# A change to a kernel

A Trainium2 kernel in raw Bass. Each change is traced through the code before it is run; then its result is given, and at the end why.

## The inputs

From the reference program:

~~~python
D_MODEL = 1024
BATCH = 1
SEQ = 1024
DEPTH = 2
N_A_LAYERS = DEPTH // 2
N_B_LAYERS = DEPTH - N_A_LAYERS
CONV_WIDTH = 31
N_HEADS = 8
HEAD_DIM = D_MODEL // N_HEADS // 2
V_DIM = 2 * HEAD_DIM
QK_WIDTH = N_HEADS * 2 * HEAD_DIM
V_WIDTH = N_HEADS * V_DIM
D_FF = -(-(8 * D_MODEL) // (3 * 256)) * 256
Q_BLOCK = 128
EPS = 1e-6
kernel_name = "yoco_conformer_diffattn_alibi"
_drawn_inputs = setup_inputs
def setup_inputs(seed: int = 0) -> dict:
    key = jax.random.key(seed)
    ks = iter(jax.random.split(key, 32))
    f32 = jnp.float32
    def nrm(shape, scale):
        return jax.random.normal(next(ks), shape, f32) * scale
    def gain(shape):
        return 1.0 + nrm(shape, 0.02)
    D = D_MODEL
    return {
        "x": nrm((BATCH, SEQ, D), 1.0),
        "conv_norm_g": gain((N_A_LAYERS, D)),
        "pw1_w": nrm((N_A_LAYERS, D, 2 * D), D ** -0.5),
        "pw1_b": nrm((N_A_LAYERS, 2 * D), 0.02),
        "dw_w": nrm((N_A_LAYERS, CONV_WIDTH, D), CONV_WIDTH ** -0.5),
        "dw_b": nrm((N_A_LAYERS, D), 0.02),
        "conv_ln_g": gain((N_A_LAYERS, D)),
        "conv_ln_b": nrm((N_A_LAYERS, D), 0.02),
        "pw2_w": nrm((N_A_LAYERS, D, D), D ** -0.5),
        "pw2_b": nrm((N_A_LAYERS, D), 0.02),
        "kv_norm_g": gain((D,)),
        "w_k": nrm((D, QK_WIDTH), D ** -0.5),
        "w_v": nrm((D, V_WIDTH), D ** -0.5),
        "attn_norm_g": gain((N_B_LAYERS, D)),
        "w_q": nrm((N_B_LAYERS, D, QK_WIDTH), D ** -0.5),
        "lambda_q1": nrm((N_B_LAYERS, HEAD_DIM), 0.1),
        "lambda_k1": nrm((N_B_LAYERS, HEAD_DIM), 0.1),
        "lambda_q2": nrm((N_B_LAYERS, HEAD_DIM), 0.1),
        "lambda_k2": nrm((N_B_LAYERS, HEAD_DIM), 0.1),
        "subln_g": gain((N_B_LAYERS, V_DIM)),
        "w_o": nrm((N_B_LAYERS, V_WIDTH, D), V_WIDTH ** -0.5),
        "ffn_norm_g": gain((DEPTH, D)),
        "ffn_w1": nrm((DEPTH, D, D_FF), D ** -0.5),
        "ffn_w3": nrm((DEPTH, D, D_FF), D ** -0.5),
        "ffn_w2": nrm((DEPTH, D_FF, D), D_FF ** -0.5),
        "final_norm_g": gain((D,)),
    }
def setup_inputs(seed=0):
    import zlib
    import numpy as np
    out = dict(_drawn_inputs(seed))
    spreads = {}
    factors = {'conv_norm_g': 3.462,
     'pw1_b': 2.898,
     'conv_ln_g': 2.968,
     'conv_ln_b': 3.198,
     'kv_norm_g': 4.477,
     'attn_norm_g': 6.401,
     'lambda_k2': 4.003,
     'subln_g': 6.205,
     'ffn_norm_g': 2.88,
     'final_norm_g': 2.812}
    for name, (base, spread) in spreads.items():
        noise = np.random.default_rng([zlib.crc32(name.encode()), seed]).standard_normal(out[name].shape)
        drawn = base * np.exp(spread * noise) if base else spread * noise
        out[name] = __import__('jax').numpy.asarray(drawn.astype(out[name].dtype))
    for name, factor in factors.items():
        out[name] = (out[name] * factor).astype(out[name].dtype)
    return out
~~~

## The kernel

This version passes the check below. Parts that the changes do not touch are left out, as marked.

~~~python
import math
from contextlib import ExitStack
import concourse.bass as bass
from concourse import mybir
F32 = mybir.dt.float32
F32R = mybir.dt.float32r
F16 = mybir.dt.float16
ALU = mybir.AluOpType
ACT = mybir.ActivationFunctionType
AX_X = mybir.AxisListType.X
P = 128
D = 1024
T = 1024
HT = 512
KC = D // P
TB = T // P
# ... lines 17 to 20 left out
HEADS = 8
# ... lines 22 to 29 left out
RING = 4
# ... lines 31 to 49 left out
KB = 1024
X_AT = 0
S_AT = 32 * KB
G_AT = S_AT + 64 * KB
RAW_AT = G_AT + 48 * KB
W_AT = RAW_AT + 8 * KB
# ... lines 56 to 58 left out
def trunk(nc, a, out):
    with ExitStack() as ctx:
# ... lines 61 to 79 left out
        ATh = at("ATh", [P, TB, 2 * P], F32R, G_AT)
# ... lines 81 to 89 left out
        raw = [at(f"raw{r}", [P, KC, P], F32, RAW_AT + r * 4 * KB) for r in range(2)]
        Wh = [at(f"Wh{r}", [P, KC, P], F32R, W_AT + r * 8 * KB) for r in range(RING)]
        Wl = [at(f"Wl{r}", [P, KC, P], F32R, W_AT + r * 8 * KB + 4 * KB) for r in range(RING)]
# ... lines 93 to 98 left out
        ob, rb = vS[:, 0:HT], vS[:, HT:T]
# ... lines 100 to 119 left out
        ps = nc.alloc_psum_tensor("ps", [P, 8, HT], F32)
# ... lines 121 to 124 left out
        x_in = [sem(f"x_in{t}") for t in range(TB)]
# ... lines 126 to 131 left out
        raw_in = [sem(f"raw_in{r}") for r in range(2)]
        raw_ok = sem("raw_ok")
        w_hi = sem("w_hi")
        w_lo = sem("w_lo")
# ... lines 136 to 164 left out
        bias_ok = sem("bias_ok")
        pj_mm = sem("pj_mm")
        pj_ev = sem("pj_ev")
        qk_hi = sem("qk_hi")
        qk_lo = sem("qk_lo")
# ... lines 170 to 174 left out
        tr_mm = sem("tr_mm")
        tr_hi = sem("tr_hi")
# ... lines 177 to 180 left out
        ostd_ok = sem("ostd_ok")
        orec_ok = sem("orec_ok")
        o_ev = sem("o_ev")
        o_hi = sem("o_hi")
        o_lo = sem("o_lo")
        wo_mm = sem("wo_mm")
# ... lines 187 to 195 left out
        def flat(ap):
            return ap.rearrange("p a b -> p (a b)")
        def n_block(turn, s):
            return turn * RING + s + 1
        def n_half(turn, s, hf, off=0):
            return turn * (2 * RING) + (2 * s + hf + 1 - 2 * off)
# ... lines 202 to 217 stand in the diff
            for n, (name, (at0, rows)) in enumerate(VECS.items()):
                src = a[name]
                flat_src = src.rearrange("a (r p) -> (a r) p", p=P) if len(src.shape) == 2 else \
                    src.rearrange("(r p) -> r p", p=P)
                sp.dma_start(vrow[at0:at0 + rows, :], flat_src).then_inc(vec_in, 16)
            sp.dma_start(dwrow[:, :, :], a["dw_w"][0].rearrange("j (c p) -> (j c) p", p=P)
                         .rearrange("(s q) p -> q s p", s=2)).then_inc(vec_in, 16)
            for n, name in enumerate(("lambda_q1", "lambda_k1", "lambda_q2", "lambda_k2")):
                sp.dma_start(lamv[:, n, :], a[name].broadcast_to([P, HD])).then_inc(vec_in, 16)
            xin = a["x"][0].rearrange("(t p) d -> t p d", p=P)
            for t in range(2):
                sp.dma_start(xrow[:, t, :], xin[t]).then_inc(x_in[t], 16)
            def load(turn, s, src, first=False):
                if not first:
                    sp.wait_ge(w_lo, turn * RING + (s - 1))
                sp.dma_start(raw[s % 2][:, 0:src.shape[1], :] if len(src.shape) == 3 else flat(raw[s % 2]),
                             src).then_inc(raw_in[s % 2], 16)
            pw1 = a["pw1_w"][0].rearrange("(k p) n -> p k n", p=P)
            pw2 = a["pw2_w"][0].rearrange("(k p) n -> p k n", p=P)
            def pw1_turn(i, first=False):
                for s in range(RING):
                    c0 = (2 * i + s // 2) * P + (s % 2) * D
                    load(TURN_PW1 + i, s, pw1[:, :, bass.ds(c0, P)], first and s < 2)
                    if first and s == 1:
                        for t in range(2, TB):
                            sp.dma_start(xrow[:, t, :], xin[t]).then_inc(x_in[t], 16)
# ... lines 244 to 246 left out
            with sp.Fori(0, KC // RING) as i:
                for s in range(RING):
                    load(TURN_PW2 + i, s, pw2[:, :, bass.ds((RING * i + s) * P, P)])
            def ffn(layer, turn0):
# ... lines 251 to 253 left out
                def group(g, size, turn):
                    with sp.Fori(0, size // 2) as i:
                        for s in range(RING):
                            c0 = (g * GROUP + 2 * i + s // 2) * P
                            load(turn + i, s, (u3 if s % 2 else u1)[:, :, bass.ds(c0, P)])
                    with sp.Fori(0, KC // RING) as i:
                        for s in range(RING):
                            load(turn + size // 2 + i, s,
                                 u2[:, bass.ds(g * GROUP, size), bass.ds((RING * i + s) * P, P)])
                with sp.Fori(0, GROUPS) as g:
                    group(g, GROUP, turn0 + g * GROUP_TURNS)
                group(GROUPS, REST, turn0 + GROUPS * GROUP_TURNS)
            ffn(0, TURN_FFN0)
            wq = a["w_q"][0].rearrange("(k p) n -> p k n", p=P)
# ... lines 268 to 289 stand in the diff
                sp.dma_start(out[0, t * P:(t + 1) * P, :], yout[:, t, :]).then_inc(stored, 16)
            sp.wait_ge(stored, 16 * TB)
        @block.gpsimd
        def _(pool):
            pool.memset(ident[:, :], 0.0).then_inc(consts, 1)
# ... lines 295 to 299 left out
            def passed(turn, s, gain=None):
                pool.wait_ge(raw_in[s % 2], turn * 32 + 16 * (s // 2 + 1))
                if gain is None:
                    pool.sem_inc(raw_ok, 1)
                else:
                    at0 = VECS[gain][0]
                    g = vec[:, at0:at0 + KC].unsqueeze(2).to_broadcast([P, KC, P])
                    r = raw[s % 2][:, :, :]
# ... lines 308 to 333 left out
            with pool.Fori(0, KC // 2 - 1) as i:
# ... lines 335 to 348 left out
            passed(TURN_FFN0, 0)
            passed(TURN_FFN0, 1)
            sum_squares(2)
            passed(TURN_FFN0, 2)
# ... lines 353 to 369 stand in the diff
                      allow_small_or_imprecise_dtypes=True).then_inc(bias_ok, 1)
            pool.wait_ge(bias_ok, 1)
            pool.tensor_scalar(bt, sc1[:, :], Q_SHIFT / QK_SCALE, 0.0, ALU.mult, ALU.add).then_inc(bias_ok, 1)
            def head_bias(h):
                pool.wait_ge(s_ev, h * (2 * TB) + 2)
                apart(pool)
                pool.wait_ge(bias_ok, 2 * h + 2)
                apart(pool)
                pool.tensor_scalar(bt, bt, 0.5, 0.0, ALU.mult, ALU.add).then_inc(bias_ok, 1)
                pool.wait_ge(bias_ok, 2 * h + 3)
# ... lines 380 to 399 stand in the diff
            sum_squares(4)
            passed(TURN_FFN1, 2)
            passed(TURN_FFN1, 3)
            pass_turns(TURN_FFN1 + 1, FFN_TURNS - 1)
            sum_squares(5)
        @block.scalar
        def _(act):
            def squares(n, k, src):
                act.wait_ge(acc_ok, k + ((KC + 1) * n + 1))
                apart(act)
                act.activation(sq[:, :], src, ACT.Square).then_inc(sq_ok, 1)
            def root(n):
                for hf in range(2):
                    act.wait_ge(var_mm, 2 * n + hf + 1)
                    act.activation(rstd[:, hf * HT:(hf + 1) * HT], ps[:, var_bank[n] + hf, :], ACT.Sqrt, bias=eps,
                                   scale=1.0 / D).then_inc(std_ok, 1)
            def renorm(n, x_base, hi_base, gain, gain_at=0):
                with act.Fori(0, KC) as k:
                    if x_base is not None:
                        act.wait_ge(x_ok, k + (x_base + 1))
                        apart(act)
                    act.activation(Sh[:, k, :], xT[:, k, :], ACT.Copy,
                                   scale=1.0 if gain is None else col(gain, gain_at + k)).then_inc(s_hi, 1)
                    squares(n, k, xT[:, k, :])
                root(n)
            for t in range(TB):
                act.wait_ge(xt_mm, t + 1)
                act.activation(xT[:, :, t * P:(t + 1) * P],
                               ps[:, 2 * (t % 4):2 * (t % 4) + 2, :].rearrange("p b (c q) -> p (b c) q", q=P),
                               ACT.Copy).then_inc(xt_ev, 1)
# ... lines 430 to 433 left out
            act.activation(flat(Wh[0]), flat(raw[0]), ACT.Copy).then_inc(w_hi, 1)
            act.wait_ge(raw_ok, 2)
            act.activation(flat(Wh[1]), flat(raw[1]), ACT.Copy).then_inc(w_hi, 1)
            act.wait_ge(vec_ev, 3)
            act.wait_ge(xt_ev, TB)
            renorm(0, None, 0, "conv_norm_g")
            def pw1_pair(turn, n, cc, next_turn, first=False):
                for s in (0, 1):
                    b = 2 * cc + s + 2
                    if first and b < RING:
                        act.wait_ge(raw_ok, b + 1)
                        act.activation(flat(Wh[b]), flat(raw[b % 2]), ACT.Copy).then_inc(w_hi, 1)
# ... lines 446 to 453 left out
                for j in range(ACT_TAPS):
# ... lines 455 to 464 left out
                    act.activation(dst[:, :], up[:, cc, j:j + T], ACT.Copy,
                                   scale=dw[:, bass.ds(j * KC + n, 1)]).then_inc(prod_ok, 1)
            def w_split(turn, s, off=0):
# ... lines 468 to 470 left out
                act.activation(flat(Wh[s2]), flat(raw[s2 % 2]), ACT.Copy).then_inc(w_hi, 1)
# ... lines 472 to 476 left out
            for hf in range(2):
                act.wait_ge(mean_mm, hf + 1)
                act.activation(mu[:, hf * HT:(hf + 1) * HT], ps[:, hf, :], ACT.Copy, scale=1.0 / D).then_inc(mu_ok, 1)
# ... lines 480 to 483 left out
            with act.Fori(0, KC) as k:
# ... lines 485 to 490 left out
                act.activation(Sh[:, k, :], cv[:, k, :], ACT.Copy).then_inc(s_hi, 1)
# ... lines 492 to 496 left out
            def ffn(layer, turn0):
                off = HEADS * RING * layer
                def group(g, size, turn):
                    with act.Fori(0, size // 2) as i:
                        for cc in range(2):
# ... lines 502 to 507 left out
                            for hf in range(2):
                                act.wait_ge(hid_t, m + (hf + 1))
                                apart(act)
                                act.activation(Gh[:, 2 * i + cc, hf * HT:(hf + 1) * HT], tmp[:, hf, 1, :],
                                               ACT.Copy).then_inc(hid_hi, 1)
# ... lines 513 to 518 left out
                    else:
                        with act.Fori(0, KC // RING) as i:
                            down(i, RING)
                with act.Fori(0, GROUPS) as g:
                    group(g, GROUP, turn0 + g * GROUP_TURNS)
# ... lines 524 to 533 stand in the diff
                    act.wait_ge(s_mm, h * (2 * TB))
                act.activation(Qh[:, :], qS[:, :], ACT.Copy).then_inc(qk_hi, 1)
                act.activation(Kh[:, :], kS[:, :], ACT.Copy).then_inc(qk_hi, 1)
            def exps(h, i, c):
                w = (i + 1) * P
                act.wait_ge(s_ev, h * (2 * TB) + (2 * i + c + 3))
                v = (sc1[:, 0:w] if c else sc0[:, i % 2, 0:w])
                m = 2 * (i % 2) + c
                act.activation(v, v, ACT.Exp, bias=negmax[:, m:m + 1], scale=-1.0,
                               accum_out=rowsum[:, m:m + 1]).then_inc(e_ok, 1)
# ... lines 544 to 556 stand in the diff
            def out_root(h, hf):
                act.wait_ge(ov_mm, h * 2 + (hf + 1))
                act.activation(rb, ps[:, 1, :], ACT.Sqrt, bias=eps, scale=1.0 / P).then_inc(ostd_ok, 1)
            def out_hi(h, hf):
                act.wait_ge(o_ev, h * 2 + (hf + 2))
# ... lines 562 to 606 stand in the diff
            for s in range(2):
                b = TURN_FFN1 * RING + s
                act.wait_ge(raw_ok, b + 1)
                act.activation(flat(Wh[s]), flat(raw[s]), ACT.Copy).then_inc(w_hi, 1)
            act.wait_ge(wo_ev, HEADS * 16 + 1)
            renorm(4, None, 4 * KC, "ffn_norm_g", KC)
            ffn(1, TURN_FFN1)
            with act.Fori(0, KC) as k:
# ... lines 615 to 617 left out
            for t in range(TB):
                act.wait_ge(yt_mm, t + 1)
                act.activation(yout[:, t, :], flat(ps[:, 2 * (t % 4):2 * (t % 4) + 2, :]),
                               ACT.Copy).then_inc(yt_ev, 1)
        @block.vector
        def _(dve):
# ... lines 624 to 627 left out
            def w_lo_of(turn, s):
                t2, s2 = turn + (s + 2) // RING, (s + 2) % RING
                dve.wait_ge(w_hi, n_block(t2, s2))
                dve.tensor_tensor(flat(Wl[s2]), flat(raw[s2 % 2]), flat(Wh[s2]).bitcast(F32),
                                  ALU.subtract).then_inc(w_lo, 1)
            def recip(n):
                for hf in range(2):
                    v = rstd[:, hf * HT:(hf + 1) * HT]
                    dve.wait_ge(std_ok, 2 * n + hf + 1)
                    dve.reciprocal(v, v).then_inc(rstd_ok, 1)
# ... lines 638 to 646 left out
            dve.tensor_copy(vec[:, :], ps[:, 6, 0:NVEC]).then_inc(vec_ev, 1)
            dve.tensor_copy(dw[:, 0:DWR], ps[:, 7, 0:DWR]).then_inc(vec_ev, 1)
            dve.tensor_copy(dw[:, DWR:2 * DWR], ps[:, 7, P:P + DWR]).then_inc(vec_ev, 1)
# ... lines 650 to 659 left out
            for b in range(2):
                dve.wait_ge(w_hi, b + 1)
                dve.tensor_tensor(flat(Wl[b]), flat(raw[b]), flat(Wh[b]).bitcast(F32), ALU.subtract).then_inc(w_lo, 1)
# ... lines 663 to 665 left out
            def pw1_pair(turn, n, cc):
# ... lines 667 to 669 left out
                for hf in range(2):
                    dve.wait_ge(mm, n_half(turn, 2 * cc + 1, hf))
                    r = rstd[:, hf * HT:(hf + 1) * HT]
                    dve.tensor_tensor(tmp[:, hf, 0, :], ps[:, gate + hf, :], r, ALU.mult).then_inc(gate_t, 1)
                    dve.tensor_tensor(tmp[:, hf, 1, :], ps[:, val + hf, :], r, ALU.mult).then_inc(val_t, 1)
# ... lines 675 to 682 left out
                for m in range(DVE_TAPS):
                    j = ACT_TAPS + m
                    wj = dw[:, bass.ds(j * KC + n, 1)]
                    src = up[:, cc, j:j + T]
                    if m == 0:
                        dve.tensor_scalar(o, src, wj, col("dw_b", n), ALU.mult, ALU.add).then_inc(conv_s, 1)
                    else:
                        dve.wait_ge(conv_s, n * DVE_TAPS + m)
                        dve.scalar_tensor_tensor(o, src, wj, o, ALU.mult, ALU.add).then_inc(conv_s, 1)
# ... lines 692 to 720 left out
            def ffn(layer, turn0, x_base):
                off = HEADS * RING * layer
                def group(g, size, turn, last):
# ... lines 724 to 751 left out
                    def down(i, splits):
                        for s in range(RING):
# ... lines 754 to 756 left out
                            for hf in range(2):
                                xs = xT[:, n, hf * HT:(hf + 1) * HT]
                                dve.wait_ge(mm, n_half(turn + size // 2 + i, s, hf, off))
                                ins = dve.tensor_tensor(xs, ps[:, 2 * s + hf, :], xs, ALU.add)
                                if hf:
                                    ins.then_inc(x_ok if last else rel, 1)
                            if last:
                                dve.wait_ge(x_ok, n + (x_base + 1))
                                dve.sem_inc(rel, 1)
                    if layer == 1 and last:
                        for i in range(KC // RING):
                            down(i, RING if i + 1 < KC // RING else RING - 2)
                    else:
                        with dve.Fori(0, KC // RING) as i:
                            down(i, RING)
                with dve.Fori(0, GROUPS) as g:
                    group(g, GROUP, turn0 + g * GROUP_TURNS, False)
                group(GROUPS, REST, turn0 + GROUPS * GROUP_TURNS, True)
# ... lines 775 to 787 stand in the diff
                else:
                    dve.tensor_tensor((kS, vS)[m // 2 - 1][:, cs], ps[:, 0, :], rstd[:, cs],
                                      ALU.mult).then_inc(pj_ev, 1)
            def qk_low(h):
                for n, (lo, hi, st) in enumerate(((Ql, Qh, qS), (Kl, Kh, kS))):
                    dve.wait_ge(qk_hi, h * 2 + (n + 1))
                    dve.tensor_tensor(lo[:, :], st[:, :], hi[:, :].bitcast(F32), ALU.subtract).then_inc(qk_lo, 1)
            def score_rows(h, i, c):
                w = (i + 1) * P
                b0 = (TB - 1 - i) * P
                dve.wait_ge(s_mm, h * (2 * TB) + (2 * i + c + 1))
                if c and i:
                    dve.wait_ge(a_ok, h * TB + i)
                apart(dve)
                m = 2 * (i % 2) + c
                dve.tensor_tensor_reduce(sc1[:, 0:w] if c else sc0[:, i % 2, 0:w],
                                         flat(ps[:, 2 + 2 * c:4 + 2 * c, :])[:, 0:w], bias[:, b0:b0 + w],
                                         -QK_SCALE / Q_SHIFT, 3e38, ALU.add, ALU.min, negmax[:, m:m + 1]).then_inc(s_ev, 1)
            def att_weights(h, i):
                w = (i + 1) * P
                p0 = sc0[:, i % 2, 0:w]
                m = 2 * (i % 2)
                dve.wait_ge(e_ok, h * (2 * TB) + (2 * i + 2))
                dve.reciprocal(rrow, rowsum[:, m:m + 2]).then_inc(att_s, 1)
                dve.wait_ge(att_s, h * ATT_STEPS + (3 * i + 1))
                dve.tensor_tensor(rlam, rrow[:, 1:2], neg_lam, ALU.mult).then_inc(att_s, 1)
                dve.wait_ge(att_s, h * ATT_STEPS + (3 * i + 2))
                dve.tensor_scalar(sc1[:, 0:w], sc1[:, 0:w], rlam, None, ALU.mult).then_inc(att_s, 1)
                dve.wait_ge(att_s, h * ATT_STEPS + (3 * i + 3))
                dve.scalar_tensor_tensor(p0, p0, rrow[:, 0:1], sc1[:, 0:w], ALU.mult, ALU.add).then_inc(a_ok, 1)
            def v_low(h, n):
                dve.wait_ge(tr_hi, h * TR + (n + 1))
                dve.tensor_tensor(flat(Vl[:, 4 * n:4 * n + 4, :]), ps[:, 6, :],
                                  flat(Vh[:, 4 * n:4 * n + 4, :]).bitcast(F32), ALU.subtract).then_inc(tr_ev, 1)
            def weights_low(h, i, n):
                j0 = 4 * n
                nj = min(4, i + 1 - j0)
                qs = slice((i % 2) * P, (i % 2 + 1) * P)
# ... lines 826 to 835 stand in the diff
                dve.wait_ge(o_hi, h * 2 + (hf + 1))
                dve.scalar_tensor_tensor(Ol[:, cs], ob, sub_g, Oh[:, cs].bitcast(F32),
                                         ALU.mult, ALU.subtract).then_inc(o_lo, 1)
            def add_out(h, m, bank):
                hf, n = m // KC, m % KC
                xs = xT[:, n, hf * HT:(hf + 1) * HT]
# ... lines 842 to 899 stand in the diff
                b = TURN_FFN1 * RING + s
                dve.wait_ge(w_hi, b + 1)
                dve.tensor_tensor(flat(Wl[s]), flat(raw[s]), flat(Wh[s]).bitcast(F32), ALU.subtract).then_inc(w_lo, 1)
            for m in range(KC, 2 * KC):
                add_out(HEADS - 1, m, 2 + m % 4)
# ... lines 905 to 907 left out
            for hf in range(2):
                cs = slice(hf * HT, (hf + 1) * HT)
# ... lines 910 to 913 left out
        def _(pe):
            def transpose(dst, src, m=P):
                return pe.transpose(dst, src, ident[0:m, 0:m])
            pe.wait_ge(consts, 4)
            pe.wait_ge(vec_in, 16 * (len(VECS) + 5))
            transpose(ps[:, 6, 0:NVEC], vrow[0:NVEC, :], NVEC).then_inc(vec_t, 1)
            for s in range(2):
                transpose(ps[:, 7, s * P:s * P + DWR], dwrow[:, s, :], DWR).then_inc(vec_t, 1)
# ... lines 922 to 935 left out
            def dense(turn, s, src_h, src_l, chunks, rel_off=0, ready=None, bank=None):
                pe.wait_ge(w_lo, n_block(turn, s))
# ... lines 938 to 958 left out
            pe.wait_ge(xt_ev, TB)
# ... lines 960 to 1013 left out
            def project(h, m, k0, k1, ready=None):
                slot = (0, 1, 0)[m // 2]
                cs = slice(m % 2 * HT, (m % 2 + 1) * HT)
                for k in range(k0, k1):
                    if ready is not None:
                        pe.wait_ge(s_lo, ready + k + 1)
                    ins = product(ps[:, 0, :], Wh[slot][:, k, :], Wl[slot][:, k, :], Sh[:, k, cs], Sl[:, k, cs],
                                  k == 0, k == KC - 1)
                if k1 == KC:
                    ins.then_inc(pj_mm, 1)
            def scores(h, i, c):
                qs = slice(i * P, (i + 1) * P)
                cp = slice(c * HD, (c + 1) * HD)
                pe.wait_ge(s_ev, h * (2 * TB) + (2 * i + c + 1))
                for n0 in range(0, (i + 1) * P, HT):
                    n1 = min((i + 1) * P, n0 + HT)
                    ins = product(ps[:, 2 + 2 * c + n0 // HT, 0:n1 - n0], Qh[cp, qs], Ql[cp, qs],
                                  Kh[cp, n0:n1], Kl[cp, n0:n1], True, True)
                ins.then_inc(s_mm, 1)
            def v_turn(h, n):
                pe.wait_ge(pj_ev, h * 6 + (5 + n + 1))
                pe.wait_ge(tr_ev, h * TR + (n + 1))
                for j in range(4):
                    ins = transpose(ps[:, 6, j * P:(j + 1) * P], vS[:, (4 * n + j) * P:(4 * n + j + 1) * P])
                ins.then_inc(tr_mm, 1)
            def weights_turn(h, i, n):
                pe.wait_ge(a_ok, h * TB + (i + 1))
                pe.wait_ge(tr_ev, h * TR + (TR_AT[i] + n + 1))
                for j in range(4 * n, min(4 * n + 4, i + 1)):
                    ins = transpose(ps[:, 6, (j - 4 * n) * P:(j - 4 * n + 1) * P], sc0[:, i % 2, j * P:(j + 1) * P])
                ins.then_inc(tr_mm, 1)
            def values(h, pair):
                i = 2 * pair + 1
                q0 = pair % 2 * 2 * P
                pe.wait_ge(tr_ev, h * TR + (TR_AT[i] + i // 4 + 2))
                if pair % 2 == 0:
                    pe.wait_ge(o_ev, h * 2 + (pair // 2 + 1))
                for j in range(i + 1):
                    c0 = P if j == i else 0
                    ins = product(ps[:, 7, q0 + c0:q0 + 2 * P], Vh[:, j, :], Vl[:, j, :],
                                  ATh[:, j, c0:2 * P], ATl[:, j, c0:2 * P], j == 0, j == i)
                ins.then_inc(pv_mm, 1)
            def out_sum(h, hf, before):
                pe.wait_ge(osq_ok, h * 2 + (hf + 1))
                pe.wait_ge(wo_ev, before)
                pe.matmul(ps[:, 1, :], ones[:, :], ob, start=True, stop=True).then_inc(ov_mm, 1)
            def unit(h, m, bank=1):
                hf, n = m // KC, m % KC
                cs = slice(hf * HT, (hf + 1) * HT)
                if m % KC == 0:
                    pe.wait_ge(o_lo, h * 2 + (hf + 1))
                pe.wait_ge(wo_ev, h * 16 + (m + 1 if bank == 1 else m - 2))
# ... lines 1066 to 1126 stand in the diff
            ffn(1, TURN_FFN1, 4, 4 * KC, HEADS * RING)
            pe.wait_ge(rel, (TURNS - HEADS) * RING + RING)
            variance(5)
            for t in range(TB):
                pe.wait_ge(y_ok, KC * (t // 4 + 1))
# ... lines 1132 to 1135 left out
                for k in range(KC):
                    ins = transpose(ps[:, 2 * (t % 4) + k // 4, (k % 4) * P:(k % 4 + 1) * P],
# ... lines 1138 to 1140 left out
_INS = ["x", "conv_norm_g", "pw1_w", "pw1_b", "dw_w", "dw_b", "conv_ln_g", "conv_ln_b", "pw2_w", "pw2_b", "kv_norm_g",
        "w_k", "w_v", "attn_norm_g", "w_q", "lambda_q1", "lambda_k1", "lambda_q2", "lambda_k2", "subln_g", "w_o",
# ... lines 1143 to 1158 left out
~~~

## The check

Each version is built for the chip and then run in the instruction-level simulator with its race detector on. The run must end, and the outputs must be finite and agree with the reference within bounds. A version can fail by a data race, a semaphore race, a deadlock, NaN or inf, wrong values, a read of memory that it has not written, or a refusal by the build. The simulator fills memory that was never written with NaN and refuses most reads of bytes that still belong to an earlier tile.

## Change 1, to the kernel above

~~~diff
--- before.py
+++ after.py
@@ -202,16 +202,34 @@
         def n_rel(turn, s):
             return turn * RING + s + 1
         ATT0 = TURN_ATT * RING
-        O_R, Q_R, K_R, V_R = range(4)
+        Q_R, K_R, V_R, O_R = range(4)
+        SLOT = {Q_R: 0, K_R: 1, V_R: 0, O_R: 3}
         def att_block(h, r):
-            return h * 4 + (ATT0 + 2 + r)
+            return h * 4 + (ATT0 + 3 + r)
+        def att_stage(r):
+            return (ATT0 + 3 + r) % 2
         def att_landed(h, r):
-            return h * 32 + 16 * ((ATT0 + 2 + r) // 2 + 1)
+            return h * 32 + 16 * ((ATT0 + 3 + r) // 2 + 1)
         TR = 14
         TR_AT = [2 + sum(1 + j // 4 for j in range(i)) for i in range(TB)]
         def groups(i):
             return range(0, i + 1, 4)
-        WO_STEPS = [[], [0, 1, 2, 3]] + [[4 + 2 * i, 5 + 2 * i] for i in range(TB - 2)]
+        BESIDE = [("w", "w", "w", ""), ("ppp", "ppw", "pppw", ""), ("ppp", "pp", "pwppw", ""),
+                  ("ppw", "ppp", "wppp", ""), ("ppw", "pp", "wpp", "pp"), ("pp", "ppw", "pp", "w"),
+                  ("pp", "p", "p", "p"), ("pp", "", "wwp", "ppw")]
+        EARLY = BESIDE[TB - 1][2].count("w") + BESIDE[TB - 1][3].count("w")
+        def beside(i, part, on_p, on_w):
+            done = "".join("".join(b) for b in BESIDE[:i]) + "".join(BESIDE[i][:part])
+            p, w = done.count("p"), done.count("w") + EARLY
+            for c in BESIDE[i][part]:
+                if c == "p":
+                    on_p(p // KC, p % KC)
+                    p += 1
+                else:
+                    on_w(-1 if w < 2 * KC else 0, w % (2 * KC))
+                    w += 1
+        def units_before(i, part=0):
+            return EARLY + ("".join("".join(b) for b in BESIDE[:i]) + "".join(BESIDE[i][:part])).count("w")
         w1, w3, w2 = a["ffn_w1"], a["ffn_w3"], a["ffn_w2"]
         @block.sync
         def _(sp):
@@ -268,22 +286,21 @@
             wk = a["w_k"].rearrange("(k p) n -> p k n", p=P)
             wv = a["w_v"].rearrange("(k p) n -> p k n", p=P)
             def att_load(h, r, src):
+                st = raw[att_stage(r)]
                 sp.wait_ge(w_lo, att_block(h, r) - 1)
-                st = raw[(ATT0 + r) % 2]
-                sp.dma_start(st[:, :, :] if len(src.shape) == 3 else flat(st), src).then_inc(raw_in[(ATT0 + r) % 2], 16)
+                sp.dma_start(st[:, :, :] if len(src.shape) == 3 else flat(st), src).then_inc(raw_in[att_stage(r)], 16)
             def qkv_cols(w, h):
                 return w[:, :, bass.ds(h * P, P)]
             wo = a["w_o"][0]
             for b, w in enumerate((wq, wk, wv)):
-                att_load(0, b - 2, qkv_cols(w, 0))
-            for r, w in ((Q_R, wq), (K_R, wk), (V_R, wv)):
-                att_load(0, r, qkv_cols(w, 1))
-            with sp.Fori(1, HEADS - 1) as h:
-                att_load(h, O_R, wo[bass.ds((h - 1) * P, P), :])
+                att_load(0, b - 3, qkv_cols(w, 0))
+            def head_blocks(h):
                 for r, w in ((Q_R, wq), (K_R, wk), (V_R, wv)):
                     att_load(h, r, qkv_cols(w, h + 1))
-            att_load(HEADS - 1, 0, wo[(HEADS - 2) * P:(HEADS - 1) * P, :])
-            att_load(HEADS - 1, 1, wo[(HEADS - 1) * P:HEADS * P, :])
+                att_load(h, O_R, wo[bass.ds(h * P, P), :])
+            with sp.Fori(0, HEADS - 1) as h:
+                head_blocks(h)
+            att_load(HEADS - 1, 0, wo[(HEADS - 1) * P:HEADS * P, :])
             ffn(1, TURN_FFN1)
             for t in range(TB):
                 sp.wait_ge(yt_ev, t + 1)
@@ -353,17 +370,17 @@
             passed(TURN_FFN0, 3)
             pass_turns(TURN_FFN0 + 1, FFN_TURNS - 1)
             def att_passed(h, r, gain=None):
-                pool.wait_ge(raw_in[(ATT0 + r) % 2], att_landed(h, r))
+                pool.wait_ge(raw_in[att_stage(r)], att_landed(h, r))
                 if gain is None:
                     pool.sem_inc(raw_ok, 1)
                 else:
                     at0 = VECS[gain][0]
                     g = vec[:, at0:at0 + KC].unsqueeze(2).to_broadcast([P, KC, P])
-                    rw = raw[(ATT0 + r) % 2][:, :, :]
+                    rw = raw[att_stage(r)][:, :, :]
                     pool.tensor_tensor(rw, rw, g, ALU.mult).then_inc(raw_ok, 1)
                     pool.wait_ge(raw_ok, att_block(h, r) + 1)
-            att_passed(0, -2, "attn_norm_g")
-            att_passed(0, -1, "kv_norm_g")
+            att_passed(0, -3, "attn_norm_g")
+            att_passed(0, -2, "kv_norm_g")
             sum_squares(3)
             bt = bias[:, :]
             pool.iota(sc1[:, :], pattern=[[1, T]], base=-(T - P), channel_multiplier=-1,
@@ -380,20 +397,22 @@
                 apart(pool)
                 pool.affine_select(out=bias[:, T - P:T], in_=bias[:, T - P:T], compare_op=ALU.is_ge, fill=MASKED,
                                    base=0, pattern=[[-1, P]], channel_multiplier=1).then_inc(bias_ok, 1)
-            head_bias(0)
-            att_passed(0, 0, "kv_norm_g")
-            att_passed(0, Q_R, "attn_norm_g")
-            att_passed(0, K_R, "kv_norm_g")
-            att_passed(0, V_R, "kv_norm_g")
-            with pool.Fori(1, HEADS - 1) as h:
-                att_passed(h, O_R)
+            att_passed(0, -1, "kv_norm_g")
+            def head_pool(h):
                 att_passed(h, Q_R, "attn_norm_g")
                 head_bias(h)
                 att_passed(h, K_R, "kv_norm_g")
                 att_passed(h, V_R, "kv_norm_g")
+                att_passed(h, O_R)
+            head_bias(0)
+            att_passed(0, Q_R, "attn_norm_g")
+            att_passed(0, K_R, "kv_norm_g")
+            att_passed(0, V_R, "kv_norm_g")
+            att_passed(0, O_R)
+            with pool.Fori(1, HEADS - 1) as h:
+                head_pool(h)
+            head_bias(HEADS - 1)
             att_passed(HEADS - 1, 0)
-            head_bias(HEADS - 1)
-            att_passed(HEADS - 1, 1)
             passed(TURN_FFN1, 0)
             passed(TURN_FFN1, 1)
             pool.wait_ge(wo_ev, HEADS * 16 + 1)
@@ -524,10 +543,11 @@
                 group(GROUPS, REST, turn0 + GROUPS * GROUP_TURNS)
             ffn(0, TURN_FFN0)
             renorm(3, KC, 3 * KC, None)
-            def att_split(h, r, slot, used_sem, used):
+            def att_split(h, r, used_sem, used, slot=None):
                 act.wait_ge(raw_ok, att_block(h, r) + 1)
                 act.wait_ge(used_sem, used)
-                act.activation(flat(Wh[slot]), flat(raw[(ATT0 + r) % 2]), ACT.Copy).then_inc(w_hi, 1)
+                act.activation(flat(Wh[SLOT[r] if slot is None else slot]), flat(raw[att_stage(r)]),
+                               ACT.Copy).then_inc(w_hi, 1)
             def split_qk(h):
                 act.wait_ge(pj_ev, h * 6 + 5)
                 if not isinstance(h, int) or h > 0:
@@ -544,13 +564,12 @@
             def v_split(h, n):
                 act.wait_ge(tr_mm, h * TR + (n + 1))
                 act.activation(flat(Vh[:, 4 * n:4 * n + 4, :]), ps[:, 6, :], ACT.Copy).then_inc(tr_hi, 1)
-            def weights_split(h, i):
-                for n, j0 in enumerate(groups(i)):
-                    nj = min(4, i + 1 - j0)
-                    act.wait_ge(tr_mm, h * TR + (TR_AT[i] + n + 1))
-                    act.activation(ATh[:, j0:j0 + nj, (i % 2) * P:(i % 2 + 1) * P],
-                                   ps[:, 6, 0:nj * P].rearrange("p (j q) -> p j q", q=P),
-                                   ACT.Copy).then_inc(tr_hi, 1)
+            def weights_split(h, i, n):
+                j0 = 4 * n
+                nj = min(4, i + 1 - j0)
+                act.wait_ge(tr_mm, h * TR + (TR_AT[i] + n + 1))
+                act.activation(ATh[:, j0:j0 + nj, (i % 2) * P:(i % 2 + 1) * P],
+                               ps[:, 6, 0:nj * P].rearrange("p (j q) -> p j q", q=P), ACT.Copy).then_inc(tr_hi, 1)
             def out_square(h, hf):
                 act.wait_ge(pv_mm, h * 4 + (2 * hf + 2))
                 act.activation(ob, ps[:, 7, :], ACT.Square).then_inc(osq_ok, 1)
@@ -562,45 +581,56 @@
                 act.activation(Oh[:, hf * HT:(hf + 1) * HT], ob, ACT.Copy, scale=sub_g).then_inc(o_hi, 1)
             def head(h, first=False, last=False):
                 for i in range(TB):
+                    more = i + 1 < TB
                     if i == 0:
                         v_split(h, 0)
-                        exps(h, 0, 0)
-                        exps(h, 0, 1)
-                        v_split(h, 1)
-                        if not first:
-                            att_split(h, O_R, 3, tr_mm, h * TR)
-                            out_square(h - 1, 1)
                         if not last:
-                            att_split(h, Q_R, 0, pj_mm, h * 6 + 6)
+                            att_split(h, Q_R, pj_mm, h * 6 + 6)
                     if i == 1 and not first:
                         out_root(h - 1, 1)
                     if i == 5:
                         out_root(h, 0)
-                    if i + 1 < TB:
+                    if i == TB - 1 and not last:
+                        split_qk(h + 1)
+                    if more:
                         exps(h, i + 1, 0)
+                    if i == 0:
+                        if not first:
+                            out_square(h - 1, 1)
+                        v_split(h, 1)
+                    weights_split(h, i, 0)
+                    if more:
                         exps(h, i + 1, 1)
-                    if i == 2 and not last:
-                        att_split(h, K_R, 1, pj_mm, h * 6 + 4)
-                    if i == 4 and not last:
-                        att_split(h, V_R, 0, pj_mm, h * 6 + 8)
-                    weights_split(h, i)
                     if i == 1 and not first:
                         out_hi(h - 1, 1)
+                    if i == 2 and not last:
+                        att_split(h, K_R, pj_mm, h * 6 + 4)
+                    if i == 3 and not last:
+                        att_split(h, V_R, pj_mm, h * 6 + 8)
+                    if i >= 4:
+                        weights_split(h, i, 1)
                     if i == 4:
                         out_square(h, 0)
                     if i == 5:
                         out_hi(h, 0)
+                    if i == 6:
+                        if first:
+                            att_split(h, O_R, pj_mm, 1)
+                        else:
+                            att_split(h, 0 if last else O_R, wo_mm, h * 16, 3)
                 if not last:
-                    split_qk(h + 1)
+                    exps(h + 1, 0, 0)
+                    exps(h + 1, 0, 1)
             act.wait_ge(raw_ok, ATT0 + 3)
             act.wait_ge(pj_mm, 2)
             act.activation(flat(Wh[0]), flat(raw[0]), ACT.Copy).then_inc(w_hi, 1)
             split_qk(0)
+            exps(0, 0, 0)
+            exps(0, 0, 1)
             head(0, first=True)
             with act.Fori(1, HEADS - 1) as h:
                 head(h)
             head(HEADS - 1, last=True)
-            att_split(HEADS - 1, 1, 3, tr_mm, HEADS * TR)
             out_square(HEADS - 1, 1)
             out_root(HEADS - 1, 1)
             out_hi(HEADS - 1, 1)
@@ -775,13 +805,16 @@
             ffn(0, TURN_FFN0, KC)
             renorm(3, 3 * KC, None)
             ATT_STEPS = 3 * TB
-            def att_lo(slot, b, r):
-                dve.wait_ge(w_hi, b + 1)
-                dve.tensor_tensor(flat(Wl[slot]), flat(raw[(ATT0 + r) % 2]), flat(Wh[slot]).bitcast(F32),
+            def att_lo(h, r, slot=None):
+                sl = SLOT[r] if slot is None else slot
+                dve.wait_ge(w_hi, att_block(h, r) + 1)
+                dve.tensor_tensor(flat(Wl[sl]), flat(raw[att_stage(r)]), flat(Wh[sl]).bitcast(F32),
                                   ALU.subtract).then_inc(w_lo, 1)
             def projected(h, m):
                 cs = slice(m % 2 * HT, (m % 2 + 1) * HT)
                 dve.wait_ge(pj_mm, h * 6 + (m + 1))
+                if m == 4 and not (isinstance(h, int) and h == 0):
+                    dve.wait_ge(o_lo, h * 2 - 1)
                 if m < 2:
                     dve.scalar_tensor_tensor(qS[:, cs], ps[:, 0, :], Q_SHIFT, rstd[:, cs],
                                              ALU.mult, ALU.mult).then_inc(pj_ev, 1)
@@ -826,10 +859,12 @@
                 dve.wait_ge(tr_hi, h * TR + (TR_AT[i] + n + 1))
                 dve.tensor_tensor(ATl[:, j0:j0 + nj, qs], ps[:, 6, 0:nj * P].rearrange("p (j q) -> p j q", q=P),
                                   ATh[:, j0:j0 + nj, qs].bitcast(F32), ALU.subtract).then_inc(tr_ev, 1)
+            def out_recip(h, hf, part):
+                v = rb[:, part * (HT // 2):(part + 1) * (HT // 2)]
+                dve.wait_ge(ostd_ok, h * 2 + (hf + 1))
+                dve.reciprocal(v, v).then_inc(orec_ok, 1)
             def out_norm(h, hf):
-                dve.wait_ge(ostd_ok, h * 2 + (hf + 1))
-                dve.reciprocal(rb, rb).then_inc(orec_ok, 1)
-                dve.wait_ge(orec_ok, h * 2 + (hf + 1))
+                dve.wait_ge(orec_ok, h * 4 + (2 * hf + 2))
                 dve.tensor_tensor(ob, ps[:, 7, :], rb, ALU.mult).then_inc(o_ev, 1)
             def out_low(h, hf):
                 cs = slice(hf * HT, (hf + 1) * HT)
@@ -842,58 +877,76 @@
                 dve.wait_ge(wo_mm, h * 16 + (m + 1))
                 dve.tensor_tensor(xs, ps[:, bank, :], xs, ALU.add).then_inc(wo_ev, 1)
             def head(h, first=False, last=False):
+                def on_p(m, k):
+                    if k == KC - 1 and not last:
+                        projected(h + 1, m)
+                def on_w(dh, m):
+                    if dh == 0:
+                        add_out(h, m, 1)
+                    elif not first:
+                        add_out(h - 1, m, 1)
                 for i in range(TB):
+                    more = i + 1 < TB
                     if i == 0:
                         v_low(h, 0)
-                        dve.wait_ge(bias_ok, 2 * h + 4)
-                        score_rows(h, 0, 0)
-                        score_rows(h, 0, 1)
-                        v_low(h, 1)
-                        if not first:
-                            att_lo(3, att_block(h, O_R), O_R)
                         if not last:
-                            att_lo(0, att_block(h, Q_R), Q_R)
-                    units = [] if first else WO_STEPS[i]
-                    for m in units[:1]:
-                        add_out(h - 1, m, 1)
-                    if i + 1 < TB:
+                            att_lo(h, Q_R)
+                    if more:
                         score_rows(h, i + 1, 0)
                     att_weights(h, i)
-                    if i + 1 < TB:
+                    if i == TB - 1 and not last:
+                        qk_low(h + 1)
+                    if i == 2 and not first:
+                        out_low(h - 1, 1)
+                    if i == 6:
+                        out_low(h, 0)
+                    beside(i, 0, on_p, on_w)
+                    if more:
                         score_rows(h, i + 1, 1)
+                    if i == 0:
+                        v_low(h, 1)
+                    beside(i, 1, on_p, on_w)
+                    if i == 1 and not first:
+                        out_recip(h - 1, 1, 0)
+                    if i == 5:
+                        out_recip(h, 0, 0)
                     weights_low(h, i, 0)
                     if i == 1 and not first:
+                        out_recip(h - 1, 1, 1)
                         out_norm(h - 1, 1)
                     if i == 5:
+                        out_recip(h, 0, 1)
                         out_norm(h, 0)
-                    if i >= 2 and not last:
-                        projected(h + 1, i - 2)
-                    for m in units[1:]:
-                        add_out(h - 1, m, 1)
+                    beside(i, 2, on_p, on_w)
+                    if i == 2 and not last:
+                        att_lo(h, K_R)
+                    if i == 3 and not last:
+                        att_lo(h, V_R)
                     if i >= 4:
                         weights_low(h, i, 1)
-                    if i == 1 and not first:
-                        out_low(h - 1, 1)
-                    if i == 5:
-                        out_low(h, 0)
-                    if i == 2 and not last:
-                        att_lo(1, att_block(h, K_R), K_R)
-                    if i == 4 and not last:
-                        att_lo(0, att_block(h, V_R), V_R)
+                    if i == 6:
+                        att_lo(h, 0 if last else O_R, 3)
+                    beside(i, 3, on_p, on_w)
                 if not last:
-                    qk_low(h + 1)
+                    dve.wait_ge(bias_ok, 2 * h + 6)
+                    score_rows(h + 1, 0, 0)
+                    score_rows(h + 1, 0, 1)
             for m in range(6):
                 projected(0, m)
                 if m == 1:
-                    att_lo(0, ATT0 + 2, 0)
+                    att_lo(0, -1, 0)
             qk_low(0)
+            dve.wait_ge(bias_ok, 4)
+            score_rows(0, 0, 0)
+            score_rows(0, 0, 1)
             head(0, first=True)
             with dve.Fori(1, HEADS - 1) as h:
                 head(h)
             head(HEADS - 1, last=True)
-            att_lo(3, att_block(HEADS - 1, 1), 1)
-            for m in range(KC):
+            for m in range(EARLY, KC):
                 add_out(HEADS - 1, m, 2 + m % 4)
+            out_recip(HEADS - 1, 1, 0)
+            out_recip(HEADS - 1, 1, 1)
             out_norm(HEADS - 1, 1)
             out_low(HEADS - 1, 1)
             for s in range(2):
@@ -1066,61 +1119,69 @@
                 product(ps[:, bank, :], Wh[3][:, n, :], Wl[3][:, n, :], Oh[:, cs], Ol[:, cs], True, True) \
                     .then_inc(wo_mm, 1)
             def head(h, first=False, last=False):
+                def on_p(m, k):
+                    if last:
+                        return
+                    if k == 0:
+                        if m % 2 == 0:
+                            pe.wait_ge(w_lo, att_block(h, Q_R + m // 2) + 1)
+                        pe.wait_ge(pj_ev, h * 6 + (6 + m + 1))
+                    project(h + 1, m, k, k + 1)
+                def on_w(dh, m):
+                    if dh == 0:
+                        if m == 0:
+                            pe.wait_ge(w_lo, att_block(h, 0 if last else O_R) + 1)
+                        unit(h, m)
+                    elif not first:
+                        unit(h - 1, m)
                 for i in range(TB):
-                    units = [] if first else WO_STEPS[i]
-                    proj = i >= 2 and not last
+                    if i == 0:
+                        v_turn(h, 0)
+                    if i == 1 and not first:
+                        out_sum(h - 1, 1, h * 16 - 15 + units_before(1))
+                        pe.wait_ge(ostd_ok, h * 2)
+                    if i == 5:
+                        out_sum(h, 0, 1 if first else h * 16 - 15 + units_before(5))
+                    if i + 1 < TB:
+                        scores(h, i + 1, 0)
+                    beside(i, 0, on_p, on_w)
+                    if i == 5:
+                        pe.wait_ge(ostd_ok, h * 2 + 1)
+                    if i + 1 < TB:
+                        scores(h, i + 1, 1)
                     if i == 0:
                         if not first:
                             values(h - 1, 3)
-                        v_turn(h, 0)
-                        pe.wait_ge(qk_lo, h * 2 + 2)
-                        scores(h, 0, 0)
-                        scores(h, 0, 1)
                         v_turn(h, 1)
-                    if i == 1 and not first:
-                        out_sum(h - 1, 1, h * 16 - 15)
-                        pe.wait_ge(w_lo, att_block(h, O_R) + 1)
-                        pe.wait_ge(ostd_ok, h * 2)
-                    if i == 5:
-                        out_sum(h, 0, 1 if first else h * 16 - 15 + WO_STEPS[5][0])
-                    if proj:
-                        if i % 2 == 0:
-                            pe.wait_ge(w_lo, att_block(h, Q_R + (i - 2) // 2) + 1)
-                        pe.wait_ge(pj_ev, h * 6 + (6 + i - 2 + 1))
-                        project(h + 1, i - 2, 0, 4)
-                    if i == 5 and not first:
-                        pe.wait_ge(ostd_ok, h * 2 + 1)
-                    for m in units[:1]:
-                        unit(h - 1, m)
                     if i % 2 == 0 and i:
                         values(h, i // 2 - 1)
-                    if i + 1 < TB:
-                        scores(h, i + 1, 0)
-                        scores(h, i + 1, 1)
-                    if proj:
-                        project(h + 1, i - 2, 4, 6)
+                    beside(i, 1, on_p, on_w)
                     weights_turn(h, i, 0)
-                    if proj:
-                        project(h + 1, i - 2, 6, 8)
-                    for m in units[1:]:
-                        unit(h - 1, m)
+                    beside(i, 2, on_p, on_w)
                     if i >= 4:
                         weights_turn(h, i, 1)
+                    beside(i, 3, on_p, on_w)
+                if not last:
+                    first_scores(h + 1)
+            def first_scores(h):
+                pe.wait_ge(qk_lo, h * 2 + 2)
+                scores(h, 0, 0)
+                scores(h, 0, 1)
             for m in range(6):
                 if m % 2 == 0:
                     pe.wait_ge(w_lo, ATT0 + m // 2 + 1)
                 pe.wait_ge(pj_ev, m + 1)
                 project(0, m, 0, KC, 3 * KC if m == 0 else None)
+            first_scores(0)
             head(0, first=True)
             with pe.Fori(1, HEADS - 1) as h:
                 head(h)
             head(HEADS - 1, last=True)
             values(HEADS - 1, 3)
-            pe.wait_ge(w_lo, att_block(HEADS - 1, 1) + 1)
             pe.wait_ge(s_ev, HEADS * 2 * TB + 2)
-            for m in range(KC):
+            for m in range(EARLY, KC):
                 unit(HEADS - 1, m, 2 + m % 4)
-            out_sum(HEADS - 1, 1, HEADS * 16 - 15)
+            out_sum(HEADS - 1, 1, HEADS * 16 - 15 + EARLY)
             for m in range(KC, 2 * KC):
                 unit(HEADS - 1, m, 2 + m % 4)
             pe.wait_ge(wo_ev, HEADS * 16 + 1)
~~~

### Trace

1. Hunks in order.
- Names: O_R moves to last, `SLOT`, `att_stage`, shifted `att_block`/`att_landed`; the `BESIDE` table replaces `WO_STEPS`.
- sync: weight load order, `raw_in`, `raw[0..1]`.
- gpsimd: `att_passed` order against `head_bias`; `raw_ok`, `bias_ok`.
- scalar: `att_split` slots, `weights_split` per group, new positions of `v_split`, `out_square`, `split_qk`, first `exps`; `Vh`, `ATh`, `Qh`, `vS` halves, banks 1, 6, 7.
- vector: `att_lo`, an `o_lo` wait in `projected`, `out_recip` in two halves with `orec_ok`, new positions of `add_out`, `v_low`, `qk_low`.
- tensor: units and projections from `BESIDE`, `values(h-1, 3)` and `v_turn(h, 0)` repositioned, `first_scores`, tail from `EARLY`.

2. Table counts. The p letters per row i are 0, 8, 8, 8, 8, 6, 5, 5 = 48 = 6 halves x 8 k. The w letters are 3, 2, 2, 2, 2, 2, 0, 3 = 16. `EARLY` = 2+1 = 3. Units of head h-1 therefore run 3,4,5 (i=0), 6,7 (i=1), 8,9 (i=2), up to 14,15 (i=5); at i=7 w = 16,17,18 gives units 0,1,2 of head h. Counts are whole.

3. Block numbers. Head 0's q, k, v use r = -3..-1, blocks ATT0..ATT0+2. Head h has Q, K, V, O at ATT0+3+4h..+6. The last is `att_block(7, 0)` = ATT0+31, so 32 blocks in all, and FFN1 starts on a whole turn. ATT0 is a multiple of 4, so the stages are Q 1, K 0, V 1, O 0. The loads, pool passes, ACT splits and DVE lows keep the order Q, K, V, O. Each load waits `w_lo` at `att_block - 1`, so the stage's previous block has been consumed.

4. W slots. V goes into slot 0 at i=3 after `pj_mm` >= 6h+8, both Q halves of h+1, which finish at i=2. K waits 6h+4, the K halves of h. O goes into slot 3 at i=6 after `wo_mm` >= 16h, all units of h-1, the last issued at i=5. `unit(h, 0)` waits the new `w_lo` at i=7. No reuse is early and no cycle appears.

5. Bank 1. `out_sum(h-1, 1)` waits 16h-15+6 = 16h-9. `unit` waits h*16+m+1, so that value means units 0..5 of h-1 evacuated. At i=5 the count is 14, so units up to 13. The tail waits 128-15+3 = 116, units 0..2 of head 7. PE waits `ostd_ok` before its next unit: 2h at i=1, 2h+1 at i=5. `orec_ok` advances by two per half, matching `h * 4 + (2 * hf + 2)`.

6. vS, which holds ob and rb. Could `projected(h+1, 4)` overwrite ob too soon? m=4 ends with p number 39, in row 6 part 0. DVE has issued `out_low(h, 0)` just before, and `dve.wait_ge(o_lo, h * 2 - 1)` is 2h+1 for h+1. Closed. `out_square(h-1, 1)` writes ob after ACT's `v_split(h, 0)` waited on the transposes of that half; `out_root(h-1, 1)` writes rb after `v_split(h, 1)`. Closed as well.

7. First scores and bias. `split_qk(h+1)` at i=7 waits `s_mm` >= 16(h+1), all sixteen of head h, the last issued at i=6. PE `first_scores` waits `qk_lo` 2(h+1)+2. DVE waits `bias_ok` 2h+6; Pool's `head_bias(h+1)` waits `s_ev` 16(h+1)+2, all rows of h, and stands behind only the Q pass, whose load needs V's low from i=3. No deadlock.

8. Vh and Vl. They are indexed by n and j only, `Vh[:, 4 * n:4 * n + 4, :]` and `Vh[:, j, :]`, with no head index, so every head uses the same bytes. `values(h-1, 3)` has i=7 and reads j = 0..7, all of both. The removed order was `values(h - 1, 3)`, then `v_turn(h, 0)`. The new PE order at i=0 is `v_turn(h, 0)`, `scores(h, 1, 0)`, one unit, `scores(h, 1, 1)`, `values(h - 1, 3)`, `v_turn(h, 1)`. Does anything hold ACT back from rewriting `Vh[:, 0:4]` before `values(h-1, 3)` has read it?

9. Take h=1. ACT opens with `v_split(1, 0)`: `act.wait_ge(tr_mm, h * TR + (n + 1))` = 15. Head 0 supplied 14 and `v_turn(1, 0)` supplies the fifteenth. That matmul now precedes `values(0, 3)`, so its completion says nothing about it. Earlier ACT waits in program order reach `s_ev` for row 0 of head 1 and `tr_mm` 14; neither comes after `values(0, 3)`. So the ACT write of `Vh[:, 0:4, :]` is not ordered after the PE read.

10. Is it instead ordered before the read, which would give wrong numbers rather than a race? PE between the two waits `s_ev` 19 and 20 (rows (1,0,0) and (1,0,1), issued by DVE before `head(1)`), and `wo_ev` 4 for `unit(0, 3)`, supplied by `add_out(0, 2)` in head 0. `values(0, 3)` itself waits `tr_ev` 0*14 + TR_AT[7] + 1 + 2 = 12+3 = 15. `v_turn(0, 0)` needs `tr_ev` 1, so that semaphore starts from 1 and 15 is the fourteenth head-0 evacuation, `weights_low(0, 7, 1)`. `v_low(1, 0)` would make 16. Its `o_ev` wait is for even pairs only. No wait covers `v_split(1, 0)` or `v_low(1, 0)`. The pair is unordered both ways, and `v_low`'s write of `Vl[:, 0:4, :]` has the same fault.

11. The Trainium skill's "The Big Picture" page states that engines run in parallel and synchronize only through semaphores, so issue order across PE and ACT gives nothing. In time, ACT can start after four transposes while PE still has two score products and a unit to do, so values for queries 768..1023 of head 0 could also mix in head 1's V.

12. Remaining accesses near it. `ATh` for head h row 0 is rewritten after `weights_turn(h, 0, 0)`, which follows `values(h-1, 3)` on PE; TensorE matmuls complete in program order by the skill's TensorE page. `Vh[:, 4:8]` is rewritten after `v_turn(h, 1)`, which also follows. Bank 7 is protected by `o_ev` 2h+1 before `values(h, 0)`. Only the first half of V is exposed.

13. Ranking. Head 0 has no `values(h-1, 3)` and shows no fault. The first fault comes at the start of head 1 and repeats in every later head: ACT's write of Vh (then DVE's write of Vl) against PE's read in `values(h-1, 3)`. The missing order holds on every schedule, so the race detector should report it before outputs are compared. Wrong values would be the consequence if it were not detected. The forecast is a data race.

Verdict before the run: it fails with a data race (chance of passing: 4 in 100).

### Result

The version failed with a data race.

~~~text
RaceCondition: Single-core race (core 0)
WRITE(Vh_69) without proper synchronization with prior op READ(Vh_69) which is PE instruction #4883, but this WRITE is only synchronized with PE instructions through #4871.
Prior Instruction I-8699 :  PE Matmult out=[dt.float32@ps_set+3840:[[4096, 128], [1, 256]]] in=[dt.float32r@ATh_63_set:[[2048, 128], [1, 256]], dt.float32r@Vh_69_set:[[1024, 128], [1, 128]]] start_tensor_calc=False stop_tensor_calc=False tile_size=(128, 128) tile_position=(0, 0) 
Current Instruction I-2222 : ACT Activation wait:S[tr_mm]>=R[Activation_tmp_2219] out=[dt.float32r@Vh_69_set:[[1024, 128], [1, 512]]] in=[dt.float32@ps_set+3072:[[4096, 128], [1, 512]], 0, 1, 0] func=ActivationFunctionType.Copy  update:S[tr_hi]++1
~~~

## Trying a fix

Steps 8 to 10 found this fault: the READ(Vh_69) is `values(h - 1, 3)`, since `ps_set+3840` is bank 7 plus 256 columns; the ACT write is `v_split(h, 0)`, ordered only through PE #4871, before #4883. The `tr_mm` increment of `v_turn(h, 0)` must follow that read.

~~~diff
--- before.py
+++ after.py
@@ -1137,4 +1137,6 @@
                 for i in range(TB):
                     if i == 0:
+                        if not first:
+                            values(h - 1, 3)
                         v_turn(h, 0)
                     if i == 1 and not first:
@@ -1151,6 +1153,4 @@
                         scores(h, i + 1, 1)
                     if i == 0:
-                        if not first:
-                            values(h - 1, 3)
                         v_turn(h, 1)
                     if i % 2 == 0 and i:
~~~

With `values(h - 1, 3)` first, the `tr_mm` increment that releases `v_split(h, 0)` follows the reads of `Vh` and `Vl`; `v_low(h, 0)` follows through `tr_hi`. Both PE calls wait for the same `tr_ev` value, 14h + 1, so the move adds no wait that could close a cycle. `pv_mm` keeps its count, and the table and early scores stay. The remaining risk is a fault in a later head or the tail that this race hid. Chance of passing: 88 in 100.

The patched version passed the check.

The check found no race or other fault in the patched version, which was not run on a chip. The patch cures the fault, for `Vl` too through `tr_hi`. It gives up issuing `v_turn(h, 0)`, the two score calls and a unit ahead of `values(h - 1, 3)`. A wait in `v_split(h, 0)` for `pv_mm` at 4h would be another place, untested.

## Why change 1 failed

The rule is that a wait on `tr_mm` covers PE work only up to the matmul whose increment satisfies it; it does not order PE reads issued later, and here no other wait does. It follows from the code, with the Trainium skill's "The Big Picture" page: engines synchronize only through semaphores. Before the change, `values(h - 1, 3)` stood in front of `v_turn(h, 0)`, so the increment followed the reads. A chip is exposed too: PE could multiply the old head's weights by the new head's V.

The trace in hindsight. The forecast of a data race was right, and steps 8 to 10 decided it. One side remark is false. Step 7 says that `head_bias(h+1)` "stands behind only the Q pass". Pool also runs the K, V and O passes of head h first, and `head_bias(HEADS - 1)` has no Q pass of its own head before it. The conclusion of no deadlock still stands. The pass agrees with the block numbers, bank 1 and `ob` findings of steps 3 to 6, whose lines the patch leaves alone.

To carry over. When a change moves an instruction whose semaphore increment releases another engine's overwrite of a buffer, or moves a read of that buffer behind it, check that each read of the old contents still comes before that increment or is covered by another wait ahead of the overwrite.
